# A change to a kernel

A Trainium2 kernel in raw Bass. Each change is traced through the code before it is run; then its result is given, and at the end why.

## The inputs

From the reference program:

~~~python
D_MODEL = 1024
BATCH = 1
SEQ = 1024
DEPTH = 2
GRID_W = 64
CTX_LEN = 256
HEAD_DIM = 64
BRANCH_W = D_MODEL // 2
MIX_W = 2 * BRANCH_W
NA_HEADS = BRANCH_W // HEAD_DIM
NA_WIN_ROWS = 8
NA_WIN_COLS = 16
GQA_HEADS = BRANCH_W // HEAD_DIM
GQA_KV_HEADS = 2
GQA_GROUP = GQA_HEADS // GQA_KV_HEADS
GQA_KV_W = GQA_KV_HEADS * HEAD_DIM
ROPE_THETA = 10000.0
ROPE_FREQS = HEAD_DIM // 4
Q_BLOCK = 128
RWKV_HEADS = BRANCH_W // HEAD_DIM
DECAY_LORA = 32
ICLR_LORA = 32
HY_WIDTH = BRANCH_W
HY_ORDER = 2
HY_POS_BANDS = 16
HY_POS_DIM = 1 + 2 * HY_POS_BANDS
HY_FILTER_HIDDEN = 64
HY_DECAY_TARGET = 1e-2
HY_FAST_DECAY_PCT = 0.3
HY_SLOW_DECAY_PCT = 1.5
NORM_EPS = 1e-6
RWKV_GN_EPS = 64e-5
N_ATTN_LAYERS = (DEPTH + 1) // 2
N_REC_LAYERS = DEPTH // 2
ATTN_SPLITS = (BRANCH_W, BRANCH_W, BRANCH_W, BRANCH_W, BRANCH_W, GQA_KV_W, GQA_KV_W, BRANCH_W)
ATTN_IN = 6 * BRANCH_W + 2 * GQA_KV_W
RWKV_SHIFT_W = 3 * BRANCH_W + 2 * DECAY_LORA + 2 * ICLR_LORA
DEPTH_2 = 1
CHUNK = 128
def setup_inputs(seed=0):
    out = dict(first_inputs(seed))
    for name, value in second_inputs(seed + 1).items():
        if name != "x":
            out[name + "_2"] = value
    return out
def setup_inputs(seed=0):
    import zlib
    import numpy as np
    out = dict(_drawn_inputs(seed))
    spreads = {}
    factors = {'gqa_q_gain': 6.051,
     'gqa_k_gain': 5.809,
     'rwkv_w_up': 3.58,
     'rwkv_gn_w': 4.69,
     'rwkv_gn_b': 3.771}
    for name, (base, spread) in spreads.items():
        noise = np.random.default_rng([zlib.crc32(name.encode()), seed]).standard_normal(out[name].shape)
        drawn = base * np.exp(spread * noise) if base else spread * noise
        out[name] = jnp.asarray(drawn.astype(out[name].dtype))
    for name, factor in factors.items():
        out[name] = (out[name] * factor).astype(out[name].dtype)
    return out
~~~

## The kernel

This version passes the check below. Parts that the changes do not touch are left out, as marked.

~~~python
from contextlib import ExitStack
import numpy as np
# ... lines 3 to 8 stand in the diff
P = 128
D = 1024
KT = D // P
LAT = 1024
CTX = 256
TOK = LAT + CTX
LT = LAT // P
# ... lines 16 to 22 left out
FF = 2816
NORM_EPS = 1e-6
class Linked:
    def __init__(self, eng, sem):
        self.eng, self.sem, self.n = eng, sem, 0
    def __call__(self, ins):
# ... lines 29 to 34 stand in the diff
    def __enter__(self):
        return self
    def sb(self, name, shape, dt=F32, side="left"):
        return self.stack.enter_context(self.nc.sbuf_tensor(f"{self.name}_{name}", shape, dt, side=side))
    def ps(self, name, shape=(P, 512), dt=F32):
        return self.stack.enter_context(self.nc.psum_tensor(f"{self.name}_{name}", list(shape), dt))
    def sem(self, name):
        s = self.stack.enter_context(self.nc.semaphore(f"{self.name}_{name}"))
        self.sems.append(s)
        return s
# ... lines 45 to 54 left out
def adaln_stage(nc, ap, pre, keep):
    name = "ada" + pre
    with Stage(nc, name) as st:
# ... lines 58 to 66 left out
        w_in, small_in, silu, spread, cols_mm, gate_mm, dve_seq = (st.sem(n) for n in (
# ... lines 68 to 70 left out
        with nc.Block() as block:
# ... lines 72 to 81 left out
            def _(act):
                act.wait_ge(small_in, 80)
                nc.scalar.activation(sc[:, :, :], cc[:, :, :], ACT.Silu).then_inc(silu, 1)
# ... lines 85 to 102 left out
            def _(dve):
# ... lines 104 to 114 left out
                dve.wait_ge(gate_mm, 1)
                for v in range(2):
# ... lines 117 to 122 stand in the diff
    with Stage(nc, name) as st:
        x = [st.sb(f"x{p}", [P, D]) for p in range(2)]
        y = [st.sb(f"y{p}", [P, D]) for p in range(2)] if y_of else None
# ... lines 126 to 131 stand in the diff
        loaded = [st.sem(f"loaded{p}") for p in range(2)]
# ... lines 133 to 138 stand in the diff
                rms_of.append((p, "y"))
            if z_row is not None:
# ... lines 141 to 147 left out
                def _(sp):
                    sp.dma_start(row[:, :], rowsrc.partition_broadcast(P)).then_inc(row_in, 16)
                    sp.wait_ge(row_in, 16)
        with nc.Fori(lo, hi) as i:
            with nc.Block() as block:
# ... lines 153 to 165 left out
                def _(act):
                    for n, (p, what) in enumerate(rms_of):
                        src = y[p] if what == "y" else x[p]
                        act.wait_ge(loaded[p], nload)
                        act.wait_ge(z_ready, n + 1)
                        nc.scalar.activation(sq[:, :], src[:, :], ACT.Square, accum_out=ss[:, n:n + 1]).then_inc(ss_ready, 1)
                        act.wait_ge(ms_ready, n + 1)
                        nc.scalar.activation(rs[:, n:n + 1], ss[:, n:n + 1], ACT.Sqrt).then_inc(rt_ready, 1)
                        if what == "n":
                            for b in range(2):
# ... lines 176 to 184 stand in the diff
                        for p in range(2):
                            pe.wait_ge(xn_ready, p + 1)
                            for b in range(2):
# ... lines 188 to 190 left out
                                mm.then_inc(trans, 1)
                @block.vector
                def _(dve):
# ... lines 194 to 200 left out
                    for p in range(2):
# ... lines 202 to 220 left out
                        if xT is not None:
                            dve.sem_inc(z_ready, 1)
                            rstd(n)
                            dve.tensor_scalar(t[p][:, :], x[p][:, :], rs[:, n:n + 1], None, ALU.mult).then_inc(xn_ready, 1)
                            n += 1
            st.clear()
# ... lines 227 to 260 stand in the diff
            def _(pe):
                for r in range(R):
# ... lines 263 to 295 stand in the diff
    with Stage(nc, f"prep{lo}") as st:
# ... lines 297 to 301 left out
        gain = st.sb("gain", [P, NH, HD])
# ... lines 303 to 305 left out
        pt = [st.ps(f"pt{i}") for i in range(8)]
        loaded = [st.sem(f"loaded{p}") for p in range(2)]
        gains_in, ss_ready, ms_ready, rt_ready, roped, trans, evac_a, evac_v, stored, dve_seq = (st.sem(n) for n in (
# ... lines 309 to 311 left out
            def _(sp):
                sp.dma_start(gq[:, 0, :], ap["gqa_q_gain"][0].partition_broadcast(P)).then_inc(gains_in, 16)
                sp.dma_start(gq[:, 1, :], ap["gqa_k_gain"][0].partition_broadcast(P)).then_inc(gains_in, 16)
            @block.vector
            def _(dve):
                link = Linked(dve, dve_seq)
                dve.wait_ge(gains_in, 32)
                link(dve.tensor_scalar(gain[:, 0:8, :], gq[:, 0:1, :].to_broadcast([P, 8, HD]), HD ** -0.5, None, ALU.mult))
                link(dve.tensor_copy(gain[:, 8:10, :], gq[:, 1:2, :].to_broadcast([P, 2, HD])))
# ... lines 321 to 408 left out
        pt = [st.ps(f"pt{i}") for i in range(3)]
# ... lines 410 to 421 left out
        scored, maxed, probs, trans, turned, summed, normed, stored, dve_seq, bias_ready = (st.sem(n) for n in (
            "scored", "maxed", "probs", "trans", "turned", "summed", "normed", "stored", "dve_seq", "bias_ready"))
# ... lines 424 to 426 left out
            tl = units[x]["tiles"]
            groups.append([list(range(g, min(g + 4, len(tl)))) for g in range(0, len(tl), 4)])
        first = [0]
# ... lines 430 to 447 left out
                def _(sp):
                    loads(sp, idx, bufs, loaded)
                    sp.wait_ge(normed, len(work))
                    o_out(sp, idx, o, stored)
                if window is not None:
                    @block.gpsimd
                    def _(pool):
                        for s in range(2):
                            pool.wait_ge(loaded[s], NLOAD[s])
                            for c, off in enumerate((8, 6, 4, 2, 0)):
                                pool.tensor_tensor(bias[s][:, c, :], table[s][:, off * HD:off * HD + 640], mask[:, c, :], ALU.add).then_inc(bias_ready, 1)
# ... lines 459 to 494 left out
                                mm = pe.matmul(po[w % 2][:, 0:HD], probT[w % 2][:, t, :], v[ks][:, u["tiles"][t], :],
                                               start=(t == 0), stop=(t == len(u["tiles"]) - 1))
# ... lines 497 to 566 left out
        zeroed, filled, stored = (st.sem(n) for n in ("zeroed", "filled", "stored"))
        with nc.Block() as block:
            @block.vector
            def _(dve):
                dve.memset(pad[:, :, :], 0.0).then_inc(zeroed, 1)
# ... lines 572 to 579 left out
def na_stage(nc, ap, ident, U, QT, REP, O):
# ... lines 581 to 598 left out
    ov = O[:, 0:HW].rearrange("(x p) (j s d) -> j p x s d", p=P, s=2, d=HD)
# ... lines 600 to 604 left out
def gqa_stage(nc, ap, ident, U, QT, O):
# ... lines 606 to 616 left out
    ov = O[:, HW:2 * HW].rearrange("(x p) (g j s d) -> g j p x s d", p=P, j=2, s=2, d=HD)
# ... lines 618 to 644 left out
def gated_stage(nc, name, ident, tiles, xT, o_of, gates_of):
    with Stage(nc, name) as st:
        o = [st.sb(f"o{p}", [P, D]) for p in range(2)]
# ... lines 648 to 654 stand in the diff
                def _(sp):
                    for p in range(2):
                        sp.dma_start(g[p][:, 0:HW], gates_of(0)(i, p)).then_inc(loaded[p], 16)
                        sp.dma_start(g[p][:, HW:D], gates_of(1)(i, p)).then_inc(loaded[p], 16)
                        sp.dma_start(o[p][:, :], o_of(i, p)).then_inc(loaded[p], 16)
                @block.scalar
                def _(act):
                    for p in range(2):
                        act.wait_ge(loaded[p], 48)
# ... lines 664 to 670 stand in the diff
                    for p in range(2):
                        dve.wait_ge(silu, p + 1)
# ... lines 673 to 681 stand in the diff
                        pe.wait_ge(gated, p + 1)
                        for b in range(2):
                            for k in range(4):
                                mm = pe.transpose(pt[2 * p + b][:, k * P:(k + 1) * P], o[p][:, (4 * b + k) * P:(4 * b + k + 1) * P], ident[:, :])
                            mm.then_inc(trans, 1)
# ... lines 687 to 689 left out
RW = 1664
# ... lines 691 to 697 left out
        zeroed, stored = st.sem("zeroed"), st.sem("stored")
        with nc.Block() as block:
            @block.vector
            def _(dve):
                dve.memset(z[:, :], 0.0).then_inc(zeroed, 1)
            @block.sync
            def _(sp):
                sp.wait_ge(zeroed, 1)
                for r in PAD_ROWS:
                    sp.dma_start(U2[r:r + 1, :], z[:, :]).then_inc(stored, 16)
                sp.wait_ge(stored, 48)
def rwkv_feature_stage(nc, ap, ident, U2, FE, segments):
    with Stage(nc, "feat") as st:
# ... lines 711 to 723 left out
        pt = st.ps("pt")
# ... lines 725 to 731 left out
            def _(dve):
                dve.memset(wup[:, :, :], 0.0).then_inc(zeroed, 1)
# ... lines 734 to 746 left out
        for tiles, row0, out0 in segments:
# ... lines 748 to 1045 left out
                                    dve.tensor_tensor(q4[d][HALF[b], x, :, HALF[b]], F[d][c][HALF[b], fld, :, :], ex[d][HALF[b], ee, :, :], ALU.mult).then_inc(s["scaled"], 1)
# ... lines 1047 to 1116 left out
        const_in, stored = st.sem("const_in"), st.sem("stored")
        loaded = [st.sem(f"loaded{p}") for p in range(2)]
        done = [st.sem(f"done{p}") for p in range(2)]
        seq = [st.sem(f"seq{p}") for p in range(2)]
        with nc.Block() as block:
            @block.sync
            def _(sp):
                for a in range(3):
                    sp.dma_start(taps[:, a, :], ap["hy_short"][0, a].partition_broadcast(P)).then_inc(const_in, 16)
                sp.wait_ge(const_in, 48)
# ... lines 1127 to 1150 left out
                def _(dve):
                    conv(dve, 0)
                @block.gpsimd
                def _(pool):
                    conv(pool, 1)
            st.clear()
def hyena_stage(nc, ap, HX, O):
    with Stage(nc, "hy") as st:
        z = st.sb("z", [P, LT, HW])
        with Stage(nc, "hyp") as sr:
# ... lines 1161 to 1165 left out
            KS = st.sb("KS", [P, 2, 8, HW])
            YS = st.sb("YS", [P, 2, 8, HW])
# ... lines 1168 to 1192 left out
        small_in, set_, hid_mm, reduced, sine, taps_mm, taps_out, squared, sums, root, seq, z_in, nyq = (sf.sem(n) for n in names)
# ... lines 1194 to 1301 left out
        ks = ss.sb("ks", [P, 2, HW])
# ... lines 1303 to 1305 left out
        k_mm, k_out, z_mm, z_out, seq = (ss.sem(n) for n in ("k_mm", "k_out", "z_mm", "z_out", "seq"))
# ... lines 1307 to 1323 left out
                def _(sp):
                    for b in range(2):
                        sp.dma_start(Fm[b][:, :, :, :], ap["dft"].rearrange("(n q) p t r f -> n q p t r f", q=2)[jj, b]).then_inc(f_in[b], 16)
# ... lines 1327 to 1343 left out
                def _(act):
                    for b in range(2):
                        for r in range(2):
                            act.wait_ge(z_mm, 2 * b + r + 1)
                            nc.scalar.copy(zs[b][:, r, :], bank[3 * r + 2][:, :]).then_inc(z_out, 1)
# ... lines 1349 to 1368 left out
                def _(sp):
                    for b in range(2):
                        sp.dma_start(Fm[b][:, :, :, :], ap["dft"].rearrange("(n q) p t r f -> n q p t r f", q=2)[jj, b]).then_inc(f_in[b], 16)
# ... lines 1372 to 1380 left out
                def _(act):
                    for b in range(2):
                        for r in range(2):
                            act.wait_ge(z_mm, 2 * b + r + 1)
                            nc.scalar.copy(zs[b][:, r, :], bank[2 * b + r][:, :]).then_inc(z_out, 1)
# ... lines 1386 to 1401 left out
        G = [st.sb(f"G{b}", [P, 16, P]) for b in range(2)]
# ... lines 1403 to 1405 left out
        acc = [st.ps(f"acc{b}") for b in range(2)]
        skip_in = st.sem("skip_in")
        g_in = [st.sem(f"g_in{b}") for b in range(2)]
        mm_done, out, stored, seq = (st.sem(n) for n in ("mm_done", "out", "stored", "seq"))
        with nc.Block() as block:
            @block.sync
            def _(sp):
                sp.dma_start(skip[:, :], ap["hy_skip"][0, order].partition_broadcast(P)).then_inc(skip_in, 16)
                sp.wait_ge(skip_in, 16)
# ... lines 1415 to 1475 left out
        const_in, ms_ready, rt_ready, centred, squared, done, stored = (st.sem(n) for n in (
            "const_in", "ms_ready", "rt_ready", "centred", "squared", "done", "stored"))
        loaded = [st.sem(f"loaded{p}") for p in range(2)]
        bonus_in = [st.sem(f"bonus_in{p}") for p in range(2)]
        seq, pseq = st.sem("seq"), st.sem("pseq")
        with nc.Block() as block:
            @block.sync
            def _(sp):
                sp.dma_start(cst[:, 0, :], ap["rwkv_gn_w"][0].partition_broadcast(P)).then_inc(const_in, 16)
                sp.dma_start(cst[:, 1, :], ap["rwkv_gn_b"][0].partition_broadcast(P)).then_inc(const_in, 16)
                sp.dma_start(cst[:, 2, :], ap["rwkv_r_k"][0].rearrange("h d -> (h d)").partition_broadcast(P)).then_inc(const_in, 16)
                sp.wait_ge(const_in, 48)
# ... lines 1488 to 1552 left out
        loaded, x_ready, exped, lns, lf, mm_done, seq = (st.sem(n) for n in ("loaded", "x_ready", "exped", "lns", "lf", "mm_done", "seq"))
        with nc.Block() as block:
            @block.sync
            def _(sp):
                sp.dma_start(f[:, :, :], U3[:, 2560:2568].rearrange("(n p) h -> p n h", p=P)).then_inc(loaded, 16)
                sp.dma_start(b[:, :], ap["b_forget_2"][0].partition_broadcast(P)).then_inc(loaded, 16)
                sp.dma_start(tri[:, :], ap["tri128"]).then_inc(loaded, 16)
            @block.scalar
            def _(act):
                act.wait_ge(x_ready, 1)
                nc.scalar.activation(g[:, :, :], g[:, :, :], ACT.Exp).then_inc(exped, 1)
                act.wait_ge(exped, 1)
                nc.scalar.activation(g[:, :, :], g[:, :, :], ACT.Ln, bias=1.0).then_inc(lns, 1)
# ... lines 1566 to 1593 left out
        pt = [st.ps(f"pt{i}") for i in range(8)]
        loaded = [st.sem(f"loaded{p}") for p in range(2)]
        filled = [st.sem(f"filled{p}") for p in range(2)]
        trans, evac, stored = (st.sem(n) for n in ("trans", "evac", "stored"))
# ... lines 1598 to 1625 left out
                def _(act):
                    for p in range(2):
                        for g in (0, 2):
                            act.wait_ge(trans, 4 * p + g + 1)
                            nc.scalar.copy(tb[:, 4 * g:4 * g + 4, p * P:(p + 1) * P], pt[4 * p + g][0:KF, :].rearrange("p (b t) -> p b t", t=P)).then_inc(evac_a, 1)
# ... lines 1631 to 1650 left out
    ov = O[:, HW:D].rearrange("(x p) (j s d) -> j p x s d", p=P, s=2, d=HD)
# ... lines 1652 to 1669 left out
        pt = [st.ps(f"pt{i}") for i in range(3)]
        pm = [st.ps(f"pm{i}") for i in range(2)]
        const_in, trans, gelu, centred, squared, ms_ready, rt_ready, v_ready, mixed, done, stored, seq = (st.sem(n) for n in (
            "const_in", "trans", "gelu", "centred", "squared", "ms_ready", "rt_ready", "v_ready", "mixed", "done", "stored", "seq"))
# ... lines 1674 to 1683 left out
            def _(pe):
                pe.wait_ge(const_in, 80)
                for g in range(HEADS):
                    pe.transpose(pt[g // 4][:, (g % 4) * P:(g % 4 + 1) * P], ws[:, g, :], ident[:, :])
                pe.transpose(pt[2][:, 0:HEADS], bs[:, :], ident[0:HEADS, 0:HEADS]).then_inc(trans, 1)
# ... lines 1689 to 1748 left out
def merge_stage(nc, ident, O, xT, gain):
    with Stage(nc, "merge") as st:
        x = [st.sb(f"x{p}", [P, D]) for p in range(2)]
        sq = st.sb("sq", [P, D])
        ss = st.sb("ss", [P, 4])
# ... lines 1754 to 1760 stand in the diff
                def _(sp):
                    for p in range(2):
                        sp.dma_start(x[p][:, :], rows(O[0:LAT], True)[i, p]).then_inc(loaded[p], 16)
                @block.scalar
                def _(act):
                    for p in range(2):
                        act.wait_ge(loaded[p], 16)
                        for h in range(2):
                            nc.scalar.activation(sq[:, h * HW:(h + 1) * HW], x[p][:, h * HW:(h + 1) * HW], ACT.Square,
                                                 accum_out=ss[:, 2 * p + h:2 * p + h + 1]).then_inc(ss_ready, 1)
                        if p == 0:
                            act.wait_ge(ss_ready, 2)
                    act.wait_ge(ms_ready, 1)
                    nc.scalar.activation(rs[:, :], ss[:, :], ACT.Sqrt).then_inc(rt_ready, 1)
# ... lines 1775 to 1782 stand in the diff
                    dve.wait_ge(ss_ready, 4)
                    dve.tensor_scalar(ss[:, :], ss[:, :], 1.0 / HW, NORM_EPS, ALU.mult, ALU.add).then_inc(ms_ready, 1)
                    dve.wait_ge(rt_ready, 1)
# ... lines 1786 to 1790 left out
                def _(pe):
                    for n in range(4):
                        pe.wait_ge(scaled, n + 1)
                        for k in range(4):
                            mm = pe.transpose(pt[n][:, k * P:(k + 1) * P], x[n // 2][:, (4 * (n % 2) + k) * P:(4 * (n % 2) + k + 1) * P], ident[:, :])
# ... lines 1796 to 1854 stand in the diff
    ov = out[:, n0:n0 + n].rearrange("r (j b n) -> j b r n", b=2, n=wn)
    gemm_stage(nc, name, xT, kt, mt, lambda j, b: wv[j, b], n // (2 * wn), wn,
               lambda j, b, m: ov[j, b][row_of(m):row_of(m) + P, :])
def build(nc, ap, out, scratch, part="ab"):
# ... lines 1859 to 1866 left out
    YS = [scratch(f"YS{d}", (LAT, HW)) for d in range(2)]
# ... lines 1868 to 1876 left out
    Y4 = scratch("Y4", (LAT, D))
    x, ctx = ap["x"][0], ap["ctx"][0]
    def pair(dram, first=0):
        v = rows(dram, True)
        return lambda i, p: v[i + (-first), p] if first else v[i, p]
    with Stage(nc, "main") as st:
# ... lines 1883 to 1886 left out
        with nc.Block() as block:
            @block.sync
            def _(sp):
                sp.dma_start(ident[:, :], ap["ident"]).then_inc(const_in, 16)
                for g, (src, lo, hi) in enumerate((("pre_mix_gain_2", 0, 8), ("pre_ffn_gain_2", 0, 8), ("out_norm_a_gain_2", 0, 4), ("out_norm_b_gain_2", 4, 8))):
                    to = {0: 0, 1: 2, 2: 1, 3: 1}[g]
                    sp.dma_start(gains[:, to, lo:hi], cols(ap[src][0]), allow_slow_non_contiguous=True).then_inc(const_in, 16)
                sp.wait_ge(const_in, 80)
        for pre in ("attn", "rec"):
            mods[pre] = (st.sb(f"modA_{pre}", [P, 2, KT]), st.sb(f"modB_{pre}", [P, 2, KT]), st.sb(f"gate_{pre}", [P, 2, D]))
# ... lines 1897 to 1903 stand in the diff
        window_table_stage(nc, ap, REP)
        attn_prep_stage(nc, ap, ident, U1, QT, (0, 5), 0, 0)
# ... lines 1906 to 1917 stand in the diff
            gemm(nc, "g3", xT, KT, LT + CT, ap["rec_w_in"][0], U2, 0, RW, 416, place)
            gemm(nc, "g4", xT, KT, LT, ap["rec_w_in"][0], U2, RW, REC_IN - RW, 320, place)
# ... lines 1920 to 1923 left out
        hyena_conv3_stage(nc, ap, U2, HX)
# ... lines 1925 to 1935 stand in the diff
            csum = s3.sb("csum", [P, LT, HEADS])
            forget_stage(nc, ap, U3, csum)
            fox_prep_stage(nc, ident, U3, csum, QF)
# ... lines 1939 to 1954 stand in the diff
    feats, window, dft, idft, alt = hyena_constants()
# ... lines 1956 to 1981 left out
~~~

## The check

Each version is built for the chip and then run in the instruction-level simulator with its race detector on. The run must end, and the outputs must be finite and agree with the reference within bounds. A version can fail by a data race, a semaphore race, a deadlock, NaN or inf, wrong values, a read of memory that it has not written, or a refusal by the build. The simulator fills memory that was never written with NaN and refuses most reads of bytes that still belong to an earlier tile.

## Change 1, to the kernel above

~~~diff
--- before.py
+++ after.py
@@ -3,6 +3,7 @@
 import concourse.bass as bass
 from concourse import mybir
 F32 = mybir.dt.float32
+F32R = mybir.dt.float32r
 ACT = mybir.ActivationFunctionType
 ALU = mybir.AluOpType
 AX = mybir.AxisListType
@@ -29,6 +30,10 @@
         self.n += 1
         ins.then_inc(self.sem, 1)
         self.eng.wait_ge(self.sem, self.n)
+def high(eng, to, src):
+    return eng.tensor_copy(to, src)
+def low(eng, to, src, hi):
+    return eng.tensor_tensor(to, src, hi.bitcast(F32), ALU.subtract)
 class Stage:
     def __init__(self, nc, name):
         self.nc, self.name, self.stack, self.sems, self.n = nc, name, ExitStack(), [], 0
@@ -117,6 +122,18 @@
                     for h in range(2):
                         s = slice(512 * h, 512 * h + 512)
                         link(dve.tensor_tensor(gate[:, v, s], pg[2 * v + h][:, :], brow[:, s], ALU.add))
+def split_blocks(nc, pool, xT, xf, i, evac, split):
+    n = 0
+    for p in range(2):
+        to = bass.ds(i * 2 * P + p * P, P)
+        for b in range(2):
+            ks = slice(4 * b, 4 * b + 4)
+            pool.wait_ge(evac, 8 * p + 4 * b + 4)
+            high(pool, xT[0][:, ks, to], xf[:, p, ks, :]).then_inc(split, 1)
+            n += 1
+            pool.wait_ge(split, n)
+            low(pool, xT[1][:, ks, to], xf[:, p, ks, :], xT[0][:, ks, to]).then_inc(split, 1)
+            n += 1
 def norm_stage(nc, name, ident, tiles, xT, x_of, y_of=None, gate=None, y_row=None, z_row=None, z_out=None,
                modA=None, modB=None):
     lo, hi = tiles
@@ -126,6 +143,7 @@
         sq = st.sb("sq", [P, D])
         t = [st.sb(f"t{p}", [P, D]) for p in range(2)]
         row = st.sb("row", [P, D])
+        xf = st.sb("xf", [P, 2, KT, P]) if xT else None
         ss = st.sb("ss", [P, 8])
         rs = st.sb("rs", [P, 8])
         pt = [st.ps(f"pt{i}") for i in range(4)]
@@ -133,6 +151,7 @@
         row_in = st.sem("row_in")
         z_ready, ss_ready, ms_ready, rt_ready, xn_ready, trans, evac, stored, dve_seq, zz = (st.sem(n) for n in (
             "z_ready", "ss_ready", "ms_ready", "rt_ready", "xn_ready", "trans", "evac", "stored", "dve_seq", "zz"))
+        split = st.sem("split")
         rms_of = []
         for p in range(2):
             if y_row is not None:
@@ -176,9 +195,13 @@
                                 act.wait_ge(trans, 2 * p + b + 1)
                                 for k in range(4 * b, 4 * b + 4, 1):
                                     nc.scalar.activation(
-                                        xT[:, k, bass.ds(i * 2 * P + p * P, P)], pt[2 * p + b][:, (k % 4) * P:(k % 4 + 1) * P],
+                                        xf[:, p, k, :], pt[2 * p + b][:, (k % 4) * P:(k % 4 + 1) * P],
                                         ACT.Identity, scale=modA[:, k:k + 1],
                                         bias=(modB[:, k:k + 1] if modB is not None else 0.0)).then_inc(evac, 1)
+                if xT is not None:
+                    @block.gpsimd
+                    def _(pool):
+                        split_blocks(nc, pool, xT, xf, i, evac, split)
                 @block.tensor
                 def _(pe):
                     if xT is not None:
@@ -227,34 +250,38 @@
 def gemm_stage(nc, name, xT, kt, mt, w_of, nb, wn, out_of):
     R = 4 if mt % 4 == 0 else 5
     per = mt // R
+    G = 4
+    kg = kt // G
     with Stage(nc, name) as st:
-        w = [st.sb(f"w{b}", [P, kt, wn]) for b in range(2)]
+        w = st.sb("w", [P, kt, wn])
+        wh = [st.sb(f"wh{b}", [P, kt, wn], F32R) for b in range(2)]
+        wl = [st.sb(f"wl{b}", [P, kt, wn], F32R) for b in range(2)]
         o = [st.sb(f"o{r}", [P, wn]) for r in range(R)]
         acc = [st.ps(f"acc{r}") for r in range(R)]
-        w_in = [st.sem(f"w_in{b}") for b in range(2)]
+        w_in, high_out, low_out = st.sem("w_in"), st.sem("high_out"), st.sem("low_out")
         summed = [st.sem(f"summed{r}") for r in range(R)]
         emptied = [st.sem(f"emptied{r}") for r in range(R)]
         stored = [st.sem(f"stored{r}") for r in range(R)]
         with nc.Block() as block:
             @block.sync
             def _(sp):
-                for b in range(2):
-                    sp.dma_start(w[b][:, :, :], w_of(0, b)).then_inc(w_in[b], 16)
+                sp.dma_start(w[:, :, :], w_of(0, 0)).then_inc(w_in, 16)
                 for r in range(R):
                     sp.sem_inc(stored[r], 16)
-                def stores(j, b):
+                def block_of(j, b, following):
+                    if following is not None:
+                        sp.wait_ge(low_out, (j * 2 + b) * G + G)
+                        sp.dma_start(w[:, :, :], w_of(*following)).then_inc(w_in, 16)
                     for m in range(mt):
                         r = m % R
                         sp.wait_ge(emptied[r], (j * 2 + b) * per + m // R + 2)
                         sp.dma_start(out_of(j, b, m), o[r][:, :]).then_inc(stored[r], 16)
                 if nb > 1:
                     with sp.Fori(0, nb - 1) as j:
-                        for b in range(2):
-                            stores(j, b)
-                            sp.wait_ge(summed[R - 1], (j * 2 + b) * per + per)
-                            sp.dma_start(w[b][:, :, :], w_of(j + 1, b)).then_inc(w_in[b], 16)
-                for b in range(2):
-                    stores(nb - 1, b)
+                        block_of(j, 0, (j, 1))
+                        block_of(j, 1, (j + 1, 0))
+                block_of(nb - 1, 0, (nb - 1, 1))
+                block_of(nb - 1, 1, None)
                 for r in range(R):
                     sp.wait_ge(stored[r], 16 * (2 * nb * per + 1))
             @block.tensor
@@ -263,33 +290,55 @@
                     pe.sem_inc(emptied[r], 1)
                 with pe.Fori(0, nb) as j:
                     for b in range(2):
-                        pe.wait_ge(w_in[b], j * 16 + 16)
                         for m in range(mt):
                             r = m % R
                             pe.wait_ge(emptied[r], (j * 2 + b) * per + m // R + 1)
                             for k in range(kt):
-                                mm = pe.matmul(acc[r][:, 0:wn], xT[:, k, m * P:(m + 1) * P], w[b][:, k, :],
-                                               start=(k == 0), stop=(k == kt - 1))
+                                if m == 0 and k % kg == 0:
+                                    pe.wait_ge(low_out, (j * 2 + b) * G + k // kg + 1)
+                                for n, (x, v) in enumerate(((0, wh), (0, wl), (1, wh))):
+                                    mm = pe.matmul(acc[r][:, 0:wn], xT[x][:, k, m * P:(m + 1) * P], v[b][:, k, :],
+                                                   start=(k == 0 and n == 0), stop=(k == kt - 1 and n == 2))
                             mm.then_inc(summed[r], 1)
-            def copies(eng, odd):
-                with eng.Fori(0, nb) as j:
-                    for b in range(2):
-                        for m in range(mt):
-                            r = m % R
-                            if m % 2 != odd:
-                                continue
-                            eng.wait_ge(summed[r], (j * 2 + b) * per + m // R + 1)
-                            eng.wait_ge(stored[r], (j * 2 + b) * per * 16 + m // R * 16 + 16)
-                            if odd:
-                                nc.scalar.copy(o[r][:, :], acc[r][:, 0:wn]).then_inc(emptied[r], 1)
-                            else:
-                                nc.vector.tensor_copy(o[r][:, :], acc[r][:, 0:wn]).then_inc(emptied[r], 1)
+            def evacuate(eng, j, b, m):
+                r = m % R
+                eng.wait_ge(summed[r], (j * 2 + b) * per + m // R + 1)
+                eng.wait_ge(stored[r], (j * 2 + b) * per * 16 + m // R * 16 + 16)
+            def program(eng, odd, evac, split):
+                split(0, 0)
+                def block_of(j, b, following):
+                    mine = [m for m in range(mt) if m % 2 == odd]
+                    for n, m in enumerate(mine):
+                        evacuate(eng, j, b, m)
+                        evac(j, b, m)
+                        if n == 1 and following is not None:
+                            split(*following)
+                if nb > 1:
+                    with eng.Fori(0, nb - 1) as j:
+                        block_of(j, 0, (j, 1))
+                        block_of(j, 1, (j + 1, 0))
+                block_of(nb - 1, 0, (nb - 1, 1))
+                block_of(nb - 1, 1, None)
             @block.scalar
             def _(act):
-                copies(act, 1)
+                def split(j, b):
+                    act.wait_ge(w_in, (j * 2 + b) * 16 + 16)
+                    for g in range(G):
+                        ks = slice(g * kg, (g + 1) * kg)
+                        nc.scalar.copy(wh[b][:, ks, :], w[:, ks, :]).then_inc(high_out, 1)
+                def evac(j, b, m):
+                    nc.scalar.copy(o[m % R][:, :], acc[m % R][:, 0:wn]).then_inc(emptied[m % R], 1)
+                program(act, 1, evac, split)
             @block.vector
             def _(dve):
-                copies(dve, 0)
+                def split(j, b):
+                    for g in range(G):
+                        ks = slice(g * kg, (g + 1) * kg)
+                        dve.wait_ge(high_out, (j * 2 + b) * G + g + 1)
+                        low(dve, wl[b][:, ks, :], w[:, ks, :], wh[b][:, ks, :]).then_inc(low_out, 1)
+                def evac(j, b, m):
+                    dve.tensor_copy(o[m % R][:, :], acc[m % R][:, 0:wn]).then_inc(emptied[m % R], 1)
+                program(dve, 0, evac, split)
 def attn_prep_stage(nc, ap, ident, U, QT, pairs, rope_rows, row0):
     NH = 10
     lo, hi = pairs
@@ -648,7 +697,7 @@
         g = [st.sb(f"g{p}", [P, D]) for p in range(2)]
         pt = [st.ps(f"pt{i}") for i in range(4)]
         loaded = [st.sem(f"loaded{p}") for p in range(2)]
-        silu, gated, trans, evac = (st.sem(n) for n in ("silu", "gated", "trans", "evac"))
+        silu, gated, trans, evac, split = (st.sem(n) for n in ("silu", "gated", "trans", "evac", "split"))
         with nc.Fori(*tiles) as i:
             with nc.Block() as block:
                 @block.sync
@@ -664,7 +713,7 @@
                         nc.scalar.activation(g[p][:, :], g[p][:, :], ACT.Silu).then_inc(silu, 1)
                     for p in range(2):
                         act.wait_ge(trans, 2 * p + 1)
-                        nc.scalar.copy(xT[:, 0:4, bass.ds(i * 2 * P + p * P, P)],
+                        nc.scalar.copy(xT[0][:, 0:4, bass.ds(i * 2 * P + p * P, P)],
                                        pt[2 * p][:, :].rearrange("p (b t) -> p b t", t=P)).then_inc(evac, 1)
                 @block.vector
                 def _(dve):
@@ -673,9 +722,16 @@
                         dve.wait_ge(loaded[p], 48)
                         dve.tensor_tensor(o[p][:, :], o[p][:, :], g[p][:, :], ALU.mult).then_inc(gated, 1)
                     for p in range(2):
+                        to = bass.ds(i * 2 * P + p * P, P)
                         dve.wait_ge(trans, 2 * p + 2)
-                        dve.tensor_copy(xT[:, 4:8, bass.ds(i * 2 * P + p * P, P)],
-                                        pt[2 * p + 1][:, :].rearrange("p (b t) -> p b t", t=P)).then_inc(evac, 1)
+                        high(dve, xT[0][:, 4:8, to], pt[2 * p + 1][:, :].rearrange("p (b t) -> p b t", t=P)).then_inc(split, 1)
+                        for b in range(2):
+                            if b:
+                                dve.wait_ge(split, p + 1)
+                            else:
+                                dve.wait_ge(evac, p + 1)
+                            low(dve, xT[1][:, 4 * b:4 * b + 4, to], pt[2 * p + b][:, :].rearrange("p (b t) -> p b t", t=P),
+                                xT[0][:, 4 * b:4 * b + 4, to])
                 @block.tensor
                 def _(pe):
                     for p in range(2):
@@ -1754,7 +1810,8 @@
         rs = st.sb("rs", [P, 4])
         pt = [st.ps(f"pt{i}") for i in range(4)]
         loaded = [st.sem(f"loaded{p}") for p in range(2)]
-        ss_ready, ms_ready, rt_ready, scaled, trans, evac, seq = (st.sem(n) for n in ("ss_ready", "ms_ready", "rt_ready", "scaled", "trans", "evac", "seq"))
+        ss_ready, ms_ready, rt_ready, scaled, trans, evac, split, seq = (st.sem(n) for n in ("ss_ready", "ms_ready", "rt_ready", "scaled", "trans", "evac", "split", "seq"))
+        xf = st.sb("xf", [P, 2, KT, P])
         with nc.Fori(0, LT // 2) as i:
             with nc.Block() as block:
                 @block.sync
@@ -1775,8 +1832,11 @@
                     for n in range(4):
                         act.wait_ge(trans, n + 1)
                         for k in range(4 * (n % 2), 4 * (n % 2) + 4):
-                            nc.scalar.activation(xT[:, k, bass.ds(i * 2 * P + (n // 2) * P, P)], pt[n][:, (k % 4) * P:(k % 4 + 1) * P],
-                                                 ACT.Copy if False else ACT.Identity, scale=gain[:, k:k + 1]).then_inc(evac, 1)
+                            nc.scalar.activation(xf[:, n // 2, k, :], pt[n][:, (k % 4) * P:(k % 4 + 1) * P],
+                                                 ACT.Identity, scale=gain[:, k:k + 1]).then_inc(evac, 1)
+                @block.gpsimd
+                def _(pool):
+                    split_blocks(nc, pool, xT, xf, i, evac, split)
                 @block.vector
                 def _(dve):
                     link = Linked(dve, seq)
@@ -1796,59 +1856,175 @@
                         mm.then_inc(trans, 1)
             st.clear()
 def ffn_in_stage(nc, ap, xT, hT):
-    NF_T = FF // P
+    turns = FF // P // 2
     wv = ap["w_ffn_in_2"][0].rearrange("(k p) (u j b n) -> j b u p k n", p=P, u=2, b=2, n=P)
     with Stage(nc, "ffi") as st:
-        w = [st.sb(f"w{b}", [P, 2, KT, P]) for b in range(2)]
-        g = [st.sb(f"g{b}", [P, LAT]) for b in range(2)]
+        w = [st.sb(f"w{u}", [P, KT, P]) for u in range(2)]
+        wh = [st.sb(f"wh{u}", [P, KT, P], F32R) for u in range(2)]
+        wl = [st.sb(f"wl{u}", [P, KT, P], F32R) for u in range(2)]
+        g = st.sb("g", [P, LAT])
         acc = [[st.ps(f"acc{b}{i}") for i in range(4)] for b in range(2)]
-        w_in = [st.sem(f"w_in{b}") for b in range(2)]
-        summed = [st.sem(f"summed{b}") for b in range(2)]
-        silu = [st.sem(f"silu{b}") for b in range(2)]
-        done = [st.sem(f"done{b}") for b in range(2)]
-        turns = NF_T // 2
+        w_in, high_out, low_out, summed = ([st.sem(f"{n}{u}") for u in range(2)] for n in ("w_in", "high_out", "low_out", "summed"))
+        silu, done = st.sem("silu"), st.sem("done")
+        def tiles(eng, tile):
+            with eng.Fori(0, turns - 1) as j:
+                tile(j * 2, 0, (j, 1))
+                tile(j * 2 + 1, 1, (j + 1, 0))
+            tile(2 * turns - 2, 0, (turns - 1, 1))
+            tile(2 * turns - 1, 1, None)
         with nc.Block() as block:
             @block.sync
             def _(sp):
-                for b in range(2):
-                    for u in range(2):
-                        sp.dma_start(w[b][:, u, :, :], wv[0, b, u]).then_inc(w_in[b], 16)
-                with sp.Fori(0, turns - 1) as j:
-                    for b in range(2):
-                        sp.wait_ge(summed[b], j * 2 + 2)
+                for u in range(2):
+                    sp.dma_start(w[u][:, :, :], wv[0, 0, u]).then_inc(w_in[u], 16)
+                def tile(t, b, following):
+                    if following is not None:
                         for u in range(2):
-                            sp.dma_start(w[b][:, u, :, :], wv[j + 1, b, u]).then_inc(w_in[b], 16)
+                            sp.wait_ge(low_out[u], t + 1)
+                            sp.dma_start(w[u][:, :, :], wv[following[0], following[1], u]).then_inc(w_in[u], 16)
+                tiles(sp, tile)
             @block.tensor
             def _(pe):
-                for b in range(2):
-                    pe.sem_inc(done[b], 1)
-                with pe.Fori(0, turns) as j:
-                    for b in range(2):
-                        pe.wait_ge(w_in[b], j * 32 + 32)
-                        pe.wait_ge(done[b], j + 1)
-                        for u in range(2):
-                            for h in range(2):
-                                for k in range(KT):
-                                    mm = pe.matmul(acc[b][2 * u + h][:, :], w[b][:, u, k, :], xT[:, k, h * 512:(h + 1) * 512], start=(k == 0), stop=(k == KT - 1))
-                            mm.then_inc(summed[b], 1)
+                pe.sem_inc(done, 2)
+                def tile(t, b, following):
+                    pe.wait_ge(done, t + 1)
+                    for u in range(2):
+                        pe.wait_ge(low_out[u], t + 1)
+                        for h in range(2):
+                            for k in range(KT):
+                                for n, (v, x) in enumerate(((wh, 0), (wh, 1), (wl, 0))):
+                                    mm = pe.matmul(acc[b][2 * u + h][:, :], v[u][:, k, :], xT[x][:, k, h * 512:(h + 1) * 512],
+                                                   start=(k == 0 and n == 0), stop=(k == KT - 1 and n == 2))
+                        mm.then_inc(summed[u], 1)
+                tiles(pe, tile)
             @block.scalar
             def _(act):
-                with act.Fori(0, turns) as j:
-                    for b in range(2):
-                        act.wait_ge(summed[b], j * 2 + 1)
-                        act.wait_ge(done[b], j + 1)
-                        for h in range(2):
-                            nc.scalar.activation(g[b][:, h * 512:(h + 1) * 512], acc[b][h][:, :], ACT.Silu).then_inc(silu[b], 1)
+                def split(t, u):
+                    act.wait_ge(w_in[u], t * 16 + 16)
+                    nc.scalar.copy(wh[u][:, :, :], w[u][:, :, :]).then_inc(high_out[u], 1)
+                for u in range(2):
+                    split(0, u)
+                def tile(t, b, following):
+                    act.wait_ge(summed[0], t + 1)
+                    if following is not None:
+                        split(t + 1, 0)
+                    act.wait_ge(done, t + 2)
+                    for h in range(2):
+                        nc.scalar.activation(g[:, h * 512:(h + 1) * 512], acc[b][h][:, :], ACT.Silu).then_inc(silu, 1)
+                    if following is not None:
+                        act.wait_ge(summed[1], t + 1)
+                        split(t + 1, 1)
+                tiles(act, tile)
             @block.vector
             def _(dve):
-                with dve.Fori(0, turns) as j:
-                    for b in range(2):
-                        dve.wait_ge(summed[b], j * 2 + 2)
-                        dve.wait_ge(silu[b], j * 2 + 2)
-                        for h in range(2):
-                            ins = dve.tensor_tensor(hT[:, bass.ds(j * 2 + b, 1), h * 512:(h + 1) * 512], g[b][:, h * 512:(h + 1) * 512].unsqueeze(1),
-                                                    acc[b][2 + h][:, :].unsqueeze(1), ALU.mult)
-                        ins.then_inc(done[b], 1)
+                def split(t, u):
+                    dve.wait_ge(high_out[u], t + 1)
+                    low(dve, wl[u][:, :, :], w[u][:, :, :], wh[u][:, :, :]).then_inc(low_out[u], 1)
+                for u in range(2):
+                    split(0, u)
+                def tile(t, b, following):
+                    if following is not None:
+                        split(t + 1, 0)
+                    dve.wait_ge(summed[1], t + 1)
+                    if following is not None:
+                        split(t + 1, 1)
+                    dve.wait_ge(silu, t * 2 + 2)
+                    for h in range(2):
+                        ins = dve.tensor_tensor(hT[:, bass.ds(t, 1), h * 512:(h + 1) * 512], g[:, h * 512:(h + 1) * 512].unsqueeze(1),
+                                                acc[b][2 + h][:, :].unsqueeze(1), ALU.mult)
+                    ins.then_inc(done, 1)
+                tiles(dve, tile)
+def ffn_out_stage(nc, w, hT, out):
+    kt = FF // P
+    wv = w.rearrange("(k p) (h n) -> h k p n", p=P, n=512)
+    ov = out.rearrange("(m p) (h n) -> h m p n", p=P, n=512)
+    with Stage(nc, "g8") as st:
+        wr = [st.sb(f"wr{s}", [P, 512]) for s in range(2)]
+        wh = [st.sb(f"wh{s}", [P, 512], F32R) for s in range(2)]
+        wl = [st.sb(f"wl{s}", [P, 512], F32R) for s in range(2)]
+        hh = [st.sb(f"hh{s}", [P, LAT], F32R) for s in range(2)]
+        hl = [st.sb(f"hl{s}", [P, LAT], F32R) for s in range(2)]
+        o = [st.sb(f"o{r}", [P, 512]) for r in range(LT)]
+        acc = [st.ps(f"acc{r}") for r in range(LT)]
+        w_in = [st.sem(f"w_in{s}") for s in range(2)]
+        h_high, h_low, w_high, w_low, step_done, summed, emptied_a, emptied_v, stored = (st.sem(n) for n in (
+            "h_high", "h_low", "w_high", "w_low", "step_done", "summed", "emptied_a", "emptied_v", "stored"))
+        def steps(eng, half, step):
+            step(half * kt, 0, 0, "first")
+            step(half * kt + 1, 1, 1, "")
+            with eng.Fori(1, kt // 2 - 1) as j:
+                for s in range(2):
+                    step(j * 2 + (half * kt + s), j * 2 + s, s, "")
+            step(half * kt + kt - 2, kt - 2, 0, "")
+            step(half * kt + kt - 1, kt - 1, 1, "last")
+        with nc.Block() as block:
+            @block.sync
+            def _(sp):
+                for s in range(2):
+                    sp.dma_start(wr[s][:, :], wv[0, s]).then_inc(w_in[s], 16)
+                for half in range(2):
+                    with sp.Fori(0, kt // 2 - 1) as j:
+                        for s in range(2):
+                            sp.wait_ge(w_low, j * 2 + (half * kt + s + 1))
+                            sp.dma_start(wr[s][:, :], wv[half, 2:].rearrange("(j s) p n -> s j p n", s=2)[s, j]).then_inc(w_in[s], 16)
+                    if half == 0:
+                        for s in range(2):
+                            sp.wait_ge(w_low, kt - 2 + s + 1)
+                            sp.dma_start(wr[s][:, :], wv[1, s]).then_inc(w_in[s], 16)
+                    for m in range(LT):
+                        sp.wait_ge(emptied_a if m % 2 else emptied_v, half * LT // 2 + m // 2 + 1)
+                        sp.dma_start(ov[half, m], o[m][:, :]).then_inc(stored, 16)
+                sp.wait_ge(stored, 16 * 2 * LT)
+            @block.tensor
+            def _(pe):
+                for half in range(2):
+                    def step(n, k, s, place):
+                        pe.wait_ge(h_low, n + 1)
+                        pe.wait_ge(w_low, n + 1)
+                        for m in range(LT):
+                            if place == "first" and half:
+                                pe.wait_ge(emptied_a if m % 2 else emptied_v, m // 2 + 1)
+                            for i, (x, v) in enumerate(((hh, wh), (hh, wl), (hl, wh))):
+                                mm = pe.matmul(acc[m][:, :], x[s][:, m * P:(m + 1) * P], v[s][:, :],
+                                               start=(place == "first" and i == 0), stop=(place == "last" and i == 2))
+                            if place == "last" and m < LT - 1:
+                                mm.then_inc(summed, 1)
+                        mm.then_inc(step_done, 1)
+                    steps(pe, half, step)
+            @block.scalar
+            def _(act):
+                for half in range(2):
+                    def step(n, k, s, place):
+                        if type(n) is not int or n >= 2:
+                            act.wait_ge(step_done, n + (-1))
+                        nc.scalar.copy(hh[s][:, :].unsqueeze(1), hT[:, bass.ds(k, 1), :]).then_inc(h_high, 1)
+                        act.wait_ge(w_in[s], (n + (2 - s)) * 8)
+                        nc.scalar.copy(wh[s][:, :], wr[s][:, :]).then_inc(w_high, 1)
+                    steps(act, half, step)
+                    for m in range(1, LT, 2):
+                        if m < LT - 1:
+                            act.wait_ge(summed, half * (LT - 1) + m + 1)
+                        else:
+                            act.wait_ge(step_done, (half + 1) * kt)
+                        if half:
+                            act.wait_ge(stored, 16 * LT)
+                        nc.scalar.copy(o[m][:, :], acc[m][:, :]).then_inc(emptied_a, 1)
+            @block.vector
+            def _(dve):
+                for half in range(2):
+                    def step(n, k, s, place):
+                        if type(n) is not int or n >= 2:
+                            dve.wait_ge(step_done, n + (-1))
+                        dve.wait_ge(h_high, n + 1)
+                        low(dve, hl[s][:, :].unsqueeze(1), hT[:, bass.ds(k, 1), :], hh[s][:, :].unsqueeze(1)).then_inc(h_low, 1)
+                        dve.wait_ge(w_high, n + 1)
+                        low(dve, wl[s][:, :], wr[s][:, :], wh[s][:, :]).then_inc(w_low, 1)
+                    steps(dve, half, step)
+                    for m in range(0, LT, 2):
+                        dve.wait_ge(summed, half * (LT - 1) + m + 1)
+                        if half:
+                            dve.wait_ge(stored, 16 * LT)
+                        dve.tensor_copy(o[m][:, :], acc[m][:, :]).then_inc(emptied_v, 1)
 def gemm(nc, name, xT, kt, mt, w, out, n0, n, wn, row_of=lambda m: m * P):
     assert n % (2 * wn) == 0
     wv = w[:, n0:n0 + n].rearrange("(k p) (j b n) -> j b p k n", p=P, b=2, n=wn)
@@ -1897,7 +2073,7 @@
             adaln_stage(nc, ap, pre, mods[pre])
         A, B, G = mods["attn"]
         with Stage(nc, "l1") as s1:
-            xT = s1.sb("xT", [P, KT, TOK])
+            xT = [s1.sb(n, [P, KT, TOK], F32R) for n in ("x_high", "x_low")]
             norm_stage(nc, "n1", ident, (0, LT // 2), xT, pair(x), modA=A[:, 0, :], modB=B[:, 0, :])
             norm_stage(nc, "n1c", ident, (LT // 2, 5), xT, pair(ctx, LT // 2), modA=A[:, 1, :], modB=B[:, 1, :])
             gemm(nc, "g1", xT, KT, LT + CT, ap["attn_w_in"][0], U1, 0, ATTN_IN, 416)
@@ -1906,12 +2082,12 @@
         na_stage(nc, ap, ident, U1, QT, REP, O1)
         gqa_stage(nc, ap, ident, U1, QT, O1)
         with Stage(nc, "l1b") as s1:
-            xT = s1.sb("xT", [P, KT, TOK])
+            xT = [s1.sb(n, [P, KT, TOK], F32R) for n in ("x_high", "x_low")]
             gated_stage(nc, "gt1", ident, (0, 5), xT, pair(O1), lambda h: pair(U1[:, 1536:2048] if h == 0 else U1[:, 2816:3328]))
             gemm(nc, "g2", xT, KT, LT + CT, ap["attn_w_out"][0], Y1, 0, D, 512)
         A2, B2, G2 = mods["rec"]
         with Stage(nc, "l2") as s2:
-            xT = s2.sb("xT", [P, KT, TOK])
+            xT = [s2.sb(n, [P, KT, TOK], F32R) for n in ("x_high", "x_low")]
             norm_stage(nc, "n2", ident, (0, LT // 2), xT, pair(x), y_of=pair(Y1[0:LAT]), gate=G[:, 0, :], z_out=pair(X1), modA=A2[:, 0, :], modB=B2[:, 0, :])
             norm_stage(nc, "n2c", ident, (LT // 2, 5), xT, pair(ctx, LT // 2), y_of=pair(Y1), gate=G[:, 1, :], modA=A2[:, 1, :], modB=B2[:, 1, :])
             place = lambda m: LAT0 + m * P if m < LT else CTX0 + (m - LT) * P
@@ -1925,11 +2101,11 @@
         hyena_stage(nc, ap, HX, O2)
         lat2 = U2[LAT0:LAT0 + LAT]
         with Stage(nc, "l2b") as s2:
-            xT = s2.sb("xT", [P, KT, LAT])
+            xT = [s2.sb(n, [P, KT, LAT], F32R) for n in ("x_high", "x_low")]
             gated_stage(nc, "gt2", ident, (0, 4), xT, pair(O2), lambda h: pair(lat2[:, RW:RW + HW] if h == 0 else lat2[:, REC_IN - HW:REC_IN]))
             gemm(nc, "g5", xT, KT, LT, ap["rec_w_out"][0], Y2, 0, D, 512)
         with Stage(nc, "l3") as s3:
-            xT = s3.sb("xT", [P, KT, LAT])
+            xT = [s3.sb(n, [P, KT, LAT], F32R) for n in ("x_high", "x_low")]
             norm_stage(nc, "n3", ident, (0, 4), xT, pair(X1), y_of=pair(Y2), gate=G2[:, 0, :], z_row=ap["final_norm"], z_out=pair(H0), modA=gains[:, 0, :])
             gemm(nc, "g6", xT, KT, LT, ap["w_in_2"][0], U3, 0, BLK_IN, 428)
         with Stage(nc, "l3a") as s3:
@@ -1939,16 +2115,16 @@
         fox_stage(nc, ap, ident, U3, QF, O3)
         spatial_stage(nc, ap, ident, U3, O3)
         with Stage(nc, "l3b") as s3:
-            xT = s3.sb("xT", [P, KT, LAT])
+            xT = [s3.sb(n, [P, KT, LAT], F32R) for n in ("x_high", "x_low")]
             merge_stage(nc, ident, O3, xT, gains[:, 1, :])
             gemm(nc, "g7", xT, KT, LT, ap["w_out_2"][0], Y3, 0, D, 512)
         with Stage(nc, "l4") as s4:
-            hT = s4.sb("hT", [P, FF // P, LAT])
             with Stage(nc, "l4a") as s5:
-                xT = s5.sb("xT", [P, KT, LAT])
+                xT = [s5.sb(n, [P, KT, LAT], F32R) for n in ("x_high", "x_low")]
                 norm_stage(nc, "n4", ident, (0, 4), xT, pair(H0), y_of=pair(Y3), y_row=ap["post_mix_gain_2"][0], z_out=pair(H2), modA=gains[:, 2, :])
+                hT = s4.sb("hT", [P, FF // P, LAT], side="right")
                 ffn_in_stage(nc, ap, xT, hT)
-            gemm(nc, "g8", hT, FF // P, LT, ap["w_ffn_out_2"][0], Y4, 0, D, 256)
+            ffn_out_stage(nc, ap["w_ffn_out_2"][0], hT, Y4)
         norm_stage(nc, "n5", ident, (0, 4), None, pair(H2), y_of=pair(Y4), y_row=ap["post_ffn_gain_2"][0], z_out=pair(out[0]))
 def constants():
     tri, keep, lev, lev0 = scan_constants()
~~~

### Trace

**1. Hunks in order.**
- Header and helpers: `F32R`, `high` (a copy), `low` (`src - hi.bitcast(F32)`).
- `split_blocks`: Pool writes `xT[0]` and `xT[1]` from `xf`, with semaphore `split`.
- `norm_stage`: `xf` [P,2,8,128] (8 KiB); ScalarE writes `xf` and Pool splits it.
- `gemm_stage`: one `w`, doubled `wh`/`wl`, semaphores `w_in`, `high_out`, `low_out`, three matmuls per k.
- `gated_stage`: ScalarE fills `xT[0][:,0:4]`; DVE fills `xT[0][:,4:8]` and all of `xT[1]`.
- `merge_stage`: same Pool split as the norm.
- `ffn_in_stage`: one slot of `w`, `wh`, `wl` per u, one `g`, 22 tiles.
- `ffn_out_stage`: new; 8 accumulators, two halves of 22 steps.
- `build`: `xT` becomes a pair of F32R tensors; `hT` moves to `side="right"` and is allocated after n4.

**2. `split_blocks`.** Does `evac >= 8*p + 4*b + 4` match the writer? ScalarE increments once per k, in order p, b, k: 4, 8, 12, 16. The waits are 4, 8, 12, 16. In merge, n=0..3 maps to p=n//2, b=n%2 with the same totals. `split` runs high 1, wait 1, low 2, high 3, wait 3; every increment comes from Pool, and value 3 needs all three. The wait between high and low also meets the Trainium skill's warning that consecutive Pool instructions are no barrier between Q7 cores. Both operands are in SBUF, so the rule that GpSimd cannot reach PSUM holds. `split` comes from `st.sem`, so it joins `self.sems`; the norm and merge loops end in the printed `st.clear()`. `xf` is reused only after the block has ended.

**3. `gated_stage`.** `evac` is now incremented by ScalarE alone. DVE waits `evac >= p+1` before `low` with b=0, which reads `pt[2*p]`: this orders DVE's read after ScalarE's read of that bank and after the write of `xT[0][:,0:4]`. For b=1 it waits `split >= p+1`, met by its own `high`. Each `low` has one PSUM input and one SBUF input, within the limit of one PSUM tensor input. The last `low` carries no increment. Does a later gemm need one? The old copy's `evac` was waited on by no printed line either; the order into the gemm comes from the end of the block.

**4. gemm, first trips (kt=8, G=4, kg=2).** SP loads `w`, `w_in`=16. ScalarE waits 16 and makes four copies, `high_out` 1..4. DVE waits g+1 for each and makes `low_out` 1..4. PE at block 0, m=0 waits 1,2,3,4 at k=0,2,4,6. Later m need no wait, because all groups are complete by then.
SP waits `low_out >= 4` and reloads `w`. Each low waited for its high, so both readers are finished. Only one `w_in` load is in flight at a time.

**5. gemm, middle block B.** Can ScalarE overwrite `wh[(B+1)%2]` while PE reads it? ScalarE splits after its second evacuation (m=3), having waited for `summed` from block B. PE matmuls complete in program order, so block B-1, the last reader, is finished. DVE splits after m=2, also from block B, and after `high_out`. For mt=8 or 10, `mine` has 4 or 5 entries, so n==1 always occurs.
Cycle check: ScalarE's split waits `w_in` at 16(B+2). SP issues that load at the start of its block B, after the stores of block B-1; those need only evacuations already passed. PE's m=5 (R=5) needs DVE's m=0, which precedes the split. DVE's split needs ScalarE's m=3, which PE can reach with accumulators emptied in the preceding block. No cycle. The last block has `following=None`, giving 2*nb loads and 2*nb splits. With nb=1 (g2, g5, g7) the printed tail alone runs both blocks.
Start is set only at k=0, n=0, and each `acc[r]` owns a bank, so no other group clears its bits.

**6. `ffn_in_stage`, turns=11.** t runs 0..19 in the loop, then 20 and 21. PE gives `done`=2 and waits t+1, so tile t starts after DVE finished t-2, the last user of `acc[b]`. ScalarE waits t+2 before writing `g`, so DVE has finished tile t-1 with it.
`wh[0]` is rewritten after `summed[0] >= t+1`, `wh[1]` after `summed[1] >= t+1`; the DVE lows follow through `high_out`. SP reloads `w[u]` after `low_out[u] >= t+1`.
Hang question: at tile t ScalarE waits for `done >= t+2` before split(t+1,1). DVE tile t-1 needs split(t,1), which ScalarE issued at the end of its tile t-1, and silu before that. At tile t DVE waits first for split(t+1,0), issued by ScalarE before its done wait. PE's u=1 needs `low_out[1] >= t+1`, already given in tile t-1. Every wait is met.
While ScalarE reads `acc[b][0..1]`, PE writes `acc[b][2..3]`, which are other banks.

**7. `ffn_out_stage`, kt=22.** Steps per half are 0, 1, then j=1..9 giving 2..19, then 20, 21. Loads: two, then j=0..9 giving k=2..21, matching `wv[half, 2:]`. The `w_in[s]` waits are (n+2-s)*8: n=0 gives 16, n=1 gives 16, n=2 gives 32, n=22 gives 192, which is twelve loads of slot 0. Correct.
Slots are reused after `step_done >= n-1`, meaning step n-2 is complete. `wr[s]` is reloaded after `w_low >= n+1`; w_low follows w_high, so both readers are done.
PE's last step gives 7 `summed` per half and one `step_done`; m=7 uses 22 or 44. Half 1 waits `emptied` m//2+1 before its starting matmuls. `o` is rewritten after `stored >= 128`, the full total of the eight first stores, while half 1's stores cannot begin before its evacuations. The final wait is 256. SP's half 0 prefetches the next half's two slots before its stores, so ScalarE's half 1 can start.

**8. Space and reads.** In l4a: `hT` 90112, `xT` pair 65536, w/wh/wl 24576, `g` 4096: 184320 bytes. Two gates add 16384 and small constants about 1 KiB, near 197 KiB against about 208. g2: 81920 + 81920 + 10240 + 17 KiB is about 187 KiB. Lines 1883 to 1886 are left out and may add a little. The FFN stages use 8 banks, gemm at most 5.
`xT` columns are all written: pairs 0..4 cover 1280 tokens, pairs 0..3 cover 1024. `hT` gets all 22 slices before `ffn_out_stage` reads them. `s5` closes before `s4`, and `hT` sits on the other side.

**9. Operands and values.** Both matmul operands are F32R and are written as F32R by engine instructions. The Trainium skill does not say how F32R rounds; the three products keep high·high, high·low and low·high, so only low·low is dropped. `wn` of 416, 320, 428 and 512 fits one bank.

**10. Weighing.** No step leaves a fault. The riskiest new access is the rewrite of single-slot `wh[u]` in `ffn_in_stage`, closed by `act.wait_ge(summed[0], t + 1)` and `act.wait_ge(summed[1], t + 1)`. What remains uncertain is the builder's view of F32R operands and the unprinted allocations. The forecast is a pass.

Verdict before the run: it passes the check (chance of passing: 77 in 100).

### Result

The version passed the check.

## Why change 1 passed

A near version failed with a semaphore race:

~~~text
SemaphoreRace: PE (I-18585) increments semaphore 107:g8_step_done from 21 to 22 and is not ordered after Pool (I-19021)'s wait for it >= 21, which can be met by PE (I-18558) (incremented it to 21) and also by this update: on hardware the wait may pass after either.
~~~

From that version to this one (the hunks that bear on the fault; one other is left out):

~~~diff
--- before.py
+++ after.py
@@ -1988,11 +1988,8 @@
                                 mm = pe.matmul(acc[m][:, :], x[s][:, m * P:(m + 1) * P], v[s][:, :],
                                                start=(place == "first" and i == 0), stop=(place == "last" and i == 2))
-                            if place == "last":
+                            if place == "last" and m < LT - 1:
                                 mm.then_inc(summed, 1)
-                        if place != "last":
-                            mm.then_inc(step_done, 1)
+                        mm.then_inc(step_done, 1)
                     steps(pe, half, step)
-                    if half == 0:
-                        pe.sem_inc(step_done, 1)
             @block.scalar
             def _(act):
@@ -2002,7 +1999,12 @@
                             act.wait_ge(step_done, n + (-1))
                         nc.scalar.copy(hh[s][:, :].unsqueeze(1), hT[:, bass.ds(k, 1), :]).then_inc(h_high, 1)
+                        act.wait_ge(w_in[s], (n + (2 - s)) * 8)
+                        nc.scalar.copy(wh[s][:, :], wr[s][:, :]).then_inc(w_high, 1)
                     steps(act, half, step)
                     for m in range(1, LT, 2):
-                        act.wait_ge(summed, half * LT + m + 1)
+                        if m < LT - 1:
+                            act.wait_ge(summed, half * (LT - 1) + m + 1)
+                        else:
+                            act.wait_ge(step_done, (half + 1) * kt)
                         if half:
                             act.wait_ge(stored, 16 * LT)
@@ -2016,21 +2018,12 @@
                         dve.wait_ge(h_high, n + 1)
                         low(dve, hl[s][:, :].unsqueeze(1), hT[:, bass.ds(k, 1), :], hh[s][:, :].unsqueeze(1)).then_inc(h_low, 1)
+                        dve.wait_ge(w_high, n + 1)
+                        low(dve, wl[s][:, :], wr[s][:, :], wh[s][:, :]).then_inc(w_low, 1)
                     steps(dve, half, step)
                     for m in range(0, LT, 2):
-                        dve.wait_ge(summed, half * LT + m + 1)
+                        dve.wait_ge(summed, half * (LT - 1) + m + 1)
                         if half:
                             dve.wait_ge(stored, 16 * LT)
                         dve.tensor_copy(o[m][:, :], acc[m][:, :]).then_inc(emptied_v, 1)
-            @block.gpsimd
-            def _(pool):
-                for half in range(2):
-                    def step(n, k, s, place):
-                        if type(n) is not int or n >= 2:
-                            pool.wait_ge(step_done, n + (-1))
-                        pool.wait_ge(w_in[s], (n + (2 - s)) * 8)
-                        high(pool, wh[s][:, :], wr[s][:, :]).then_inc(w_high, 1)
-                        pool.wait_ge(w_high, n + 1)
-                        low(pool, wl[s][:, :], wr[s][:, :], wh[s][:, :]).then_inc(w_low, 1)
-                    steps(pool, half, step)
 def gemm(nc, name, xT, kt, mt, w, out, n0, n, wn, row_of=lambda m: m * P):
     assert n % (2 * wn) == 0
~~~

The easiest place to break was reuse of slots in `ffn_out_stage`. ScalarE and DVE rewrite slot s of `hh`, `hl`, `wh`, `wl` after `wait_ge(step_done, n + (-1))`, which must mean that step n-2 has finished. `mm.then_inc(step_done, 1)`, now on every step, keeps that true: all 44 increments ride on a step's last matmul, and the Trainium skill states that matmuls complete in program order, so a later increment cannot stand in for an earlier one.

In the near version steps 0 to 20 of half 0 gave 21 increments, and `pe.sem_inc(step_done, 1)` the 22nd. The message's "from 21 to 22" is therefore that line. From I-18558 to I-18585 is 27, which fits two waits, 24 matmuls and the `sem_inc`. Pool's wait for 21 is its step 22, before it rewrites `wh[0]`, which step 20 reads. By the skill's rule an increment by the sequencer waits only for dispatch of earlier instructions, so it could supply the count while step 20 is in flight. That is likely a hazard on the chip too (not run). The repair also moves this split from Pool to ScalarE and DVE, which evacuate half 0 before their step 22, so the waiter that the message names is gone as well.

The last matmul's increment went to `step_done`, so `summed` gives 7 per half; ScalarE's m=7 waits for `(half + 1) * kt`, 22 or 44, and DVE waits with `half * (LT - 1)`.

The trace in hindsight. The forecast was right. Step 7 decided it for the new stage: "7 `summed` per half and one `step_done`; m=7 uses 22 or 44" recounts correctly, as do the `w_in` values 16, 16, 32 and 192.

Step 7 stopped short of the deciding point. It took "step n-2 is complete" from the count without asking what kind of instruction makes each increment; step 5 had the matmul order for gemm only. The risk named at the end, `wh[u]` in `ffn_in_stage`, is closed but is not where the near version broke.

Step 8 rested on left-out allocations and step 9 left the F32R rules open. The pass settles both for the build and the check's bounds.

To carry over. When a step counter guards slot reuse, check what kind of instruction makes each increment: a trailing `sem_inc` on the same engine that is ordered neither after the wait nor after the increments that the wait counts can fill the count without proving that earlier matmuls have finished.
